# Up-projection phase: in-place Winograd sums on the activation tiles with per-buffer store semaphores, and a new schedule for the down-weight sums and the second-half input load

A Trainium2 kernel in raw Bass, reviewed for correctness before it was run.

## The reference

~~~python
import math
import jax, jax.numpy as jnp
from jax import lax
import numpy as np
D_MODEL = 1024
BATCH = 1
SEQ = 2048
DEPTH = 1
HEAD_DIM = 64
D_DIFF = D_MODEL // 2
D_DIL = D_MODEL - D_DIFF
DIFF_V_DIM = 2 * HEAD_DIM
N_HEADS_DIFF = D_DIFF // DIFF_V_DIM
N_HEADS_DIL = D_DIL // HEAD_DIM
D_MIX = D_DIFF + D_DIL
D_IN = 3 * D_DIFF + 3 * D_DIL
DIL_PATTERNS = ((128, 1), (512, 4), (2048, 16))
DIL_BLOCK = 64
Q_BLOCK = 128
D_FF = 4 * D_MODEL
D_PLE = 256
ROPE_THETA = 10000.0
NORM_EPS = 1e-6
SUBLN_EPS = 1e-5
NEG_INF = -1e30
kernel_name = "hybrid_diffattn_dilated_encoder_layer"
def rms_norm(x, g, eps=NORM_EPS):
    xf = x.astype(jnp.float32)
    y = xf * lax.rsqrt(jnp.mean(xf * xf, axis=-1, keepdims=True) + eps)
    return (y * g.astype(jnp.float32)).astype(x.dtype)
def rope_tables(seq):
    inv = ROPE_THETA ** (-jnp.arange(0, HEAD_DIM, 2, dtype=jnp.float32) / HEAD_DIM)
    ang = jnp.arange(seq, dtype=jnp.float32)[:, None] * inv[None, :]
    return jnp.cos(ang), jnp.sin(ang)
def apply_rope(t, cos, sin):
    t1, t2 = jnp.split(t.astype(jnp.float32), 2, axis=-1)
    out = jnp.concatenate([t1 * cos - t2 * sin, t1 * sin + t2 * cos], axis=-1)
    return out.astype(t.dtype)
def diff_attention(q, k, v, lam, subln_g, lam_init):
    B, H, _, S, Dh = q.shape
    nq = S // Q_BLOCK
    scale = Dh ** -0.5
    qb = q.reshape(B, H, 2, nq, Q_BLOCK, Dh).transpose(3, 0, 1, 2, 4, 5)
    kf = k.astype(jnp.float32)
    vf = v.astype(jnp.float32)
    def block(qblk):
        s = jnp.einsum('bhmqd,bhmkd->bhmqk', qblk.astype(jnp.float32) * scale, kf)
        pr = jax.nn.softmax(s, axis=-1)
        a = pr[:, :, 0] - lam * pr[:, :, 1]
        return jnp.einsum('bhqk,bhkd->bhqd', a, vf)
    o = lax.map(block, qb)
    o = o.transpose(1, 2, 0, 3, 4).reshape(B, H, S, 2 * Dh)
    o = rms_norm(o, subln_g, SUBLN_EPS) * (1.0 - lam_init)
    return o
def dilated_branch(q, k, v, dilation, radius):
    B, H, S, Dh = q.shape
    L = S // dilation
    def split(t):
        return t.reshape(B, H, L, dilation, Dh).transpose(0, 1, 3, 2, 4)
    qs, ks, vs = split(q), split(k), split(v)
    nb = -(-L // DIL_BLOCK)
    Lp = nb * DIL_BLOCK
    qb = jnp.pad(qs, ((0, 0), (0, 0), (0, 0), (0, Lp - L), (0, 0)))
    qb = qb.reshape(B, H, dilation, nb, DIL_BLOCK, Dh)
    def windows(t):
        tp = jnp.pad(t, ((0, 0), (0, 0), (0, 0), (DIL_BLOCK, Lp - L + DIL_BLOCK), (0, 0)))
        tb = tp.reshape(B, H, dilation, nb + 2, DIL_BLOCK, Dh)
        return jnp.concatenate([tb[:, :, :, :-2], tb[:, :, :, 1:-1], tb[:, :, :, 2:]], axis=-2)
    kw, vw = windows(ks), windows(vs)
    s = jnp.einsum('bhrnqd,bhrnkd->bhrnqk', qb.astype(jnp.float32),
                   kw.astype(jnp.float32)) * (Dh ** -0.5)
    a = jnp.arange(DIL_BLOCK)[:, None]
    c = jnp.arange(3 * DIL_BLOCK)[None, :]
    off = c - DIL_BLOCK - a
    kpos = (jnp.arange(nb)[:, None, None] - 1) * DIL_BLOCK + c[None]
    mask = (jnp.abs(off)[None] <= radius) & (kpos >= 0) & (kpos < L)
    s = jnp.where(mask, s, NEG_INF)
    lse = jax.nn.logsumexp(s, axis=-1)
    pr = jnp.exp(s - lse[..., None])
    o = jnp.einsum('bhrnqk,bhrnkd->bhrnqd', pr, vw.astype(jnp.float32))
    o = o.reshape(B, H, dilation, Lp, Dh)[:, :, :, :L]
    lse = lse.reshape(B, H, dilation, Lp)[:, :, :, :L]
    o = o.transpose(0, 1, 3, 2, 4).reshape(B, H, S, Dh)
    lse = lse.transpose(0, 1, 3, 2).reshape(B, H, S)
    return o, lse
def dilated_attention(q, k, v):
    outs, lses = [], []
    for window, dilation in DIL_PATTERNS:
        o, l = dilated_branch(q, k, v, dilation, window // (2 * dilation))
        outs.append(o)
        lses.append(l)
    w = jax.nn.softmax(jnp.stack(lses, axis=0), axis=0)
    return jnp.sum(w[..., None] * jnp.stack(outs, axis=0), axis=0)
def setup_inputs(seed: int = 0) -> dict:
    key = jax.random.key(seed)
    ks = jax.random.split(key, 20)
    f32 = jnp.float32
    nrm = lambda k, shape, s: jax.random.normal(k, shape, f32) * s
    gain = lambda k, shape: 1.0 + 0.05 * jax.random.normal(k, shape, f32)
    return {
        "x": jax.random.normal(ks[0], (BATCH, SEQ, D_MODEL), f32),
        "p": jax.random.normal(ks[1], (DEPTH, BATCH, SEQ, D_PLE), f32),
        "w_in": nrm(ks[2], (DEPTH, D_MODEL, D_IN), D_MODEL ** -0.5),
        "w_out": nrm(ks[3], (DEPTH, D_MIX, D_MODEL), D_MIX ** -0.5),
        "g_mix": gain(ks[4], (DEPTH, D_MODEL)),
        "lambda_q1": nrm(ks[5], (DEPTH, HEAD_DIM), 0.1),
        "lambda_k1": nrm(ks[6], (DEPTH, HEAD_DIM), 0.1),
        "lambda_q2": nrm(ks[7], (DEPTH, HEAD_DIM), 0.1),
        "lambda_k2": nrm(ks[8], (DEPTH, HEAD_DIM), 0.1),
        "g_subln": gain(ks[9], (DEPTH, DIFF_V_DIM)),
        "g_mlp": gain(ks[10], (DEPTH, D_MODEL)),
        "w_up": nrm(ks[11], (DEPTH, D_MODEL, D_FF), D_MODEL ** -0.5),
        "w_down": nrm(ks[12], (DEPTH, D_FF, D_MODEL), 0.5 * D_FF ** -0.5),
        "g_ple": gain(ks[13], (DEPTH, D_MODEL)),
        "w_ple_gate": nrm(ks[14], (DEPTH, D_MODEL, D_MODEL), D_MODEL ** -0.5),
        "w_ple_proj": nrm(ks[15], (DEPTH, D_PLE, D_MODEL), D_PLE ** -0.5),
        "g_final": gain(ks[16], (D_MODEL,)),
    }
def reference(x, p, w_in, w_out, g_mix, lambda_q1, lambda_k1, lambda_q2, lambda_k2, g_subln,
              g_mlp, w_up, w_down, g_ple, w_ple_gate, w_ple_proj, g_final):
    B, S, _ = x.shape
    cos, sin = rope_tables(S)
    splits = [D_DIFF, 2 * D_DIFF, 3 * D_DIFF, 3 * D_DIFF + D_DIL, 3 * D_DIFF + 2 * D_DIL]
    h = x
    for i in range(DEPTH):
        hn = rms_norm(h, g_mix[i])
        proj = hn @ w_in[i]
        qd, kd, vd, qg, kg, vg = jnp.split(proj, splits, axis=-1)
        qd = apply_rope(qd.reshape(B, S, N_HEADS_DIFF, 2, HEAD_DIM).transpose(0, 2, 3, 1, 4), cos, sin)
        kd = apply_rope(kd.reshape(B, S, N_HEADS_DIFF, 2, HEAD_DIM).transpose(0, 2, 3, 1, 4), cos, sin)
        vd = vd.reshape(B, S, N_HEADS_DIFF, DIFF_V_DIM).transpose(0, 2, 1, 3)
        lam_init = 0.8 - 0.6 * math.exp(-0.3 * i)
        lam = (jnp.exp(jnp.sum(lambda_q1[i].astype(jnp.float32) * lambda_k1[i].astype(jnp.float32)))
               - jnp.exp(jnp.sum(lambda_q2[i].astype(jnp.float32) * lambda_k2[i].astype(jnp.float32)))
               + lam_init)
        od = diff_attention(qd, kd, vd, lam, g_subln[i], lam_init)
        od = od.transpose(0, 2, 1, 3).reshape(B, S, D_DIFF)
        qg = apply_rope(qg.reshape(B, S, N_HEADS_DIL, HEAD_DIM).transpose(0, 2, 1, 3), cos, sin)
        kg = apply_rope(kg.reshape(B, S, N_HEADS_DIL, HEAD_DIM).transpose(0, 2, 1, 3), cos, sin)
        vg = vg.reshape(B, S, N_HEADS_DIL, HEAD_DIM).transpose(0, 2, 1, 3)
        og = dilated_attention(qg, kg, vg)
        og = og.transpose(0, 2, 1, 3).reshape(B, S, D_DIL)
        mixed = jnp.concatenate([od, og], axis=-1).astype(h.dtype)
        h = h + mixed @ w_out[i]
        hn = rms_norm(h, g_mlp[i])
        h = h + jnp.square(jax.nn.relu(hn @ w_up[i])) @ w_down[i]
        gate = jax.nn.sigmoid(rms_norm(h, g_ple[i]) @ w_ple_gate[i])
        h = h + gate * (p[i] @ w_ple_proj[i])
    return rms_norm(h, g_final)
_drawn_inputs = setup_inputs
def setup_inputs(seed=0):
    import zlib
    import numpy as np
    out = dict(_drawn_inputs(seed))
    spreads = {}
    factors = {'lambda_q1': 8.0, 'lambda_k2': 3.149, 'g_ple': 7.338}
    for name, (base, spread) in spreads.items():
        noise = np.random.default_rng([zlib.crc32(name.encode()), seed]).standard_normal(out[name].shape)
        drawn = base * np.exp(spread * noise) if base else spread * noise
        out[name] = __import__('jax').numpy.asarray(drawn.astype(out[name].dtype))
    for name, factor in factors.items():
        out[name] = (out[name] * factor).astype(out[name].dtype)
    return out
~~~

## The kernel before

This version passed the check below.

Parts that the change does not touch are left out, as marked.

~~~python
from collections import namedtuple
from contextlib import ExitStack
import numpy as np
import concourse.bass as bass
from concourse import mybir
P = 128
SEQ = 2048
DM = 1024
TILES = SEQ // P
PAIRS = TILES // 2
KC = DM // P
HD = 64
GROUP = 512
MAPS = GROUP // HD
D_FF = 4 * DM
D_PLE = 256
NORM_EPS = 1e-6
SUBLN_EPS = 1e-5
SCALE = HD ** -0.5
NEG = -1e30
PATTERNS = ((128, 1), (512, 4), (2048, 16))
RADIUS = 64
LAM_INIT = 0.8 - 0.6 * 1.0
ALU = mybir.AluOpType
ACT = mybir.ActivationFunctionType
F32 = mybir.dt.float32
F32R = mybir.dt.float32r
AX = mybir.AxisListType
class Kit:
    def __init__(self, nc, dram):
        self.nc, self.dram, self.sems = nc, dram, []
    def sem(self, name):
        self.sems.append(self.nc.alloc_semaphore(name=name))
# ... lines 34 to 45 left out
KB = 1024
def place(kit, name, kb, shape, dt=F32):
    return Places(kit.nc, "", FIXED + int(kb * KB))(name, shape, dt)
FIXED = 6 * KB
# ... lines 50 to 87 left out
def project_phase(kit, block, fixed):
    nc, D = kit.nc, kit.dram
    PW = 2 * P
    V_PAIRS = ((0, 0), (0, 1), (1, 0))
    LAST_V = (1, 1)
    QK_PAIRS = tuple((kind, pair, g) for kind in range(2) for pair in range(2) for g in range(2))
    NV, NQ = len(V_PAIRS), len(QK_PAIRS)
    LAST = NV + NQ
    V_UNITS = NV * TILES
    BLOCKS = SEQ // GROUP
    QK_UNITS = NQ * BLOCKS
    QK_END = V_UNITS + 2 * QK_UNITS
    X_SLOTS, BANKS = 5, 4
    with ExitStack() as mem:
        ps = lambda name, shape: mem.enter_context(nc.psum_tensor("a_" + name, shape, F32))
# ... lines 103 to 454 left out
def differential_phase(kit, block, fixed, project):
    nc, D = kit.nc, kit.dram
    HEADS, VD, KT = MAPS // 2, 2 * HD, SEQ // P
    HALF = SEQ // 2
    STEPS = HEADS * TILES
    UNITS = tuple((m, f) for m in range(2) for f in range(2))
    QT = 4 * P
    RING = 3
    SPLIT = 50
    with ExitStack() as mem:
        ps = lambda name, shape: mem.enter_context(nc.psum_tensor("c_" + name, shape, F32))
# ... lines 466 to 495 left out
        S = {name: kit.sem("c_" + name) for name in names.split()}
# ... lines 497 to 729 left out
def dilated_phase(kit, block, fixed, differ, mix, finished):
    nc, D = kit.nc, kit.dram
    HEADS, NP = MAPS, len(PATTERNS)
    WORK = NP * PAIRS
    EDGE = RADIUS
    VW = 2 * HD + 2
    W1 = HD + 1
    KEYS = P + 2 * RADIUS
    SUB = [TILES // d for _, d in PATTERNS]
    CHUNKS = [n + 1 if n > 1 else 1 for n in SUB]
    BASE = [0, CHUNKS[0], CHUNKS[0] + CHUNKS[1] * PATTERNS[1][1]]
    N_CHUNKS = BASE[2] + CHUNKS[2] * PATTERNS[2][1]
    V_LOADS = [16 * (d + 2 if n > 1 else 1) for (_, d), n in zip(PATTERNS, SUB)]
    STORES = [16 * (d if n > 1 else 1) for (_, d), n in zip(PATTERNS, SUB)]
    with ExitStack() as mem:
        ps = lambda name, shape: mem.enter_context(nc.psum_tensor("b_" + name, shape, F32))
# ... lines 746 to 775 left out
        S = {name: kit.sem("b_" + name) for name in names.split()}
        MASK, EXP, TURN, VALUES, OUT = 1, 2, 3, 4, 5
        LAST = OUT
        TOTAL = HEADS * WORK
# ... lines 780 to 814 left out
        if True:
# ... lines 816 to 960 left out
            def _(pool):
# ... lines 962 to 999 left out
                for h in range(HEADS):
# ... lines 1001 to 1004 left out
                    if h == 1:
                        pool.wait_ge(stored[0], STORES[0] * h)
                        pool.wait_ge(S["exp"], 2 * WORK)
                        pool.wait_ge(S["pv"], WORK)
# ... lines 1009 to 1062 left out
        def wait_stored(sp):
            for p in range(NP):
                sp.wait_ge(stored[p], STORES[p] * HEADS)
            sp.wait_ge(md_stored, sum(STORES))
        def wait_banks(pe):
# ... lines 1068 to 1073 left out
class Mix:
    def __init__(self, kit, fixed):
# ... lines 1076 to 1089 left out
        NP, H = len(PATTERNS), MAPS
# ... lines 1091 to 1095 left out
        with ExitStack() as mem:
            ps = lambda name, shape: mem.enter_context(kit.nc.psum_tensor("d_" + name, shape, F32))
# ... lines 1098 to 1129 left out
    def turn_h(self, pe, t):
        nc, S = self.nc, self.S
        pe.wait_ge(S["hn"], t + 1)
        for b in range(2):
# ... lines 1134 to 1138 left out
            ins.then_inc(S["h_turn"], 1)
    def store_xt(self, sp, t):
        sp.wait_ge(self.S["h_out"], 2 * t + 2)
        sp.dma_start(self.D["xt"][t], self.xt[t % 2][:]).then_inc(self.xt_stored[t % 2], 16)
# ... lines 1143 to 1148 left out
    def wait_products(self, eng, t):
        eng.wait_ge(self.S["acc"], 2 * t + 2)
    def wait_half(self, eng):
        eng.wait_ge(self.S["a_done"], 1)
# ... lines 1153 to 1159 left out
    def square(self, act, t):
        S = self.S
# ... lines 1162 to 1167 left out
    def scale(self, act, t):
        S = self.S
# ... lines 1170 to 1172 left out
    def means(self, dve, t):
# ... lines 1174 to 1177 left out
        self.nc.vector.tensor_scalar(self.mean[:, v], self.ssq[:, v], 1.0 / DM, NORM_EPS,
                                     ALU.mult, ALU.add).then_inc(S["mean"], 1)
    def h_out(self, dve, t):
        if t == 0:
# ... lines 1182 to 1196 left out
    def program(self, block, dilated, up):
        nc, D, S, fixed = self.nc, self.D, self.S, self.fixed
        h, nd, md, mixed = self.h, self.nd, self.md, self.mixed
        NP, H, G = len(PATTERNS), MAPS, 2
        LATER = 8
        @block.sync
        def _(sp):
# ... lines 1204 to 1234 left out
                if t:
                    store_h(t - 1)
                if t >= 2:
                    self.store_xt(sp, t - 2)
                if 4 <= t < 4 + LATER:
                    self.wait_xt(sp, t - 4)
                    up.load_xt(sp, 0, t - 4)
            store_h(TILES - 1)
            self.store_xt(sp, TILES - 2)
            self.store_xt(sp, TILES - 1)
        @block.scalar
        def _(act):
            def m_hi(t, b):
                if t >= 2:
                    act.wait_ge(S["acc"], 2 * (t - 2) + 2)
                act.wait_ge(self.m_turn[b], t + 1)
                nc.scalar.copy(self.mt_hi[t % 2][:, 4 * b:4 * b + 4].rearrange("p c t -> p (c t)"),
                               self.m_turned[:, b]).then_inc(self.m_hi[b], 1)
            def split_b(c):
                act.wait_ge(self.w_in[1], 16)
                nc.scalar.copy(self.wb_hi[:, c], self.wb_raw[:, c]).then_inc(S["wb_hi"], 1)
            def weigh(t):
                act.wait_ge(S["below"], t + 1)
# ... lines 1258 to 1289 left out
        def _(dve):
# ... lines 1291 to 1299 left out
            def merge(t):
# ... lines 1301 to 1314 left out
                nc.vector.tensor_reduce(self.total[:], self.wden[:].rearrange("p k h -> p h k"),
                                        AX.X, ALU.add).then_inc(S["total"], 1)
                dve.wait_ge(S["total"], t + 1)
                nc.vector.reciprocal(self.rtotal[:], self.total[:]).then_inc(S["rtotal"], 1)
# ... lines 1319 to 1327 left out
            def residual(t):
                dve.wait_ge(self.x_in[t % 4], 16 * (t // 4 + 1))
                for g in range(G):
                    dve.wait_ge(S["acc"], 2 * t + g + 1)
                    cols = slice(g * GROUP, (g + 1) * GROUP)
                    nc.vector.tensor_tensor(h[t % 4][:, cols], self.acc[:, t % 2, g], h[t % 4][:, cols],
                                            ALU.add).then_inc(S["h"], 1)
            m_lo(0, 0)
            dilated.last_output(dve)
# ... lines 1337 to 1366 left out
        def _(pool):
            def merge(t):
                first = nd[t % 2][:, :H]
                pool.wait_ge(S["parts"], t + 1)
                nc.gpsimd.tensor_tensor(first, first, nd[t % 2][:, H:2 * H], ALU.add).then_inc(S["two"], 1)
                pool.wait_ge(S["two"], t + 1)
                if t >= 2:
                    pool.wait_ge(self.m_turn[1], t - 1)
                nc.gpsimd.tensor_tensor(mixed[t % 2][:, GROUP:].rearrange("p (h d) -> p h d", d=HD), first,
                                        nd[t % 2][:, 2 * H:], ALU.add).then_inc(S["merged"], 1)
            merge(0)
            merge(1)
# ... lines 1379 to 1390 left out
        def _(pe):
# ... lines 1392 to 1402 left out
            def products(t, g, first, last):
# ... lines 1404 to 1417 left out
                if last == KC:
                    ins.then_inc(S["acc"], 1)
                elif t == TILES - 1 and g == G - 1:
                    ins.then_inc(S["a_done"], 1)
# ... lines 1422 to 1453 left out
class Up:
    STEPS, HALVES, HT = 2 * D_FF // 256, 2, TILES // 2
    FB = STEPS // HALVES
    Q = 7
    def __init__(self, kit, fixed, mix):
# ... lines 1459 to 1464 left out
        self.b_raw = [place(kit, f"e_b_raw{q}", kb + 8, quarter) for q, kb in enumerate(homes)]
        self.a = place(kit, "e_a", 68, [P, KC // 2, 6, P])
        homes = [188.5, 192.5, 196.5, 80, 84, 88, 92]
        self.a_hi = [place(kit, f"e_a_hi{q}", kb, part, F32R) for q, kb in enumerate(homes)]
        self.a_lo = [place(kit, f"e_a_lo{q}", kb + 2, part, F32R) for q, kb in enumerate(homes)]
        self.s4 = place(kit, "e_s4", homes[6] + 2, part)
        self.p1, self.p7, self.u2 = (place(kit, "e_" + n, kb, [P, 512]) for n, kb in (("p1", 120), ("p7", 122), ("u2", 64)))
        self.u21, self.u22, self.u11, self.u12 = (
            place(kit, f"e_u{n}", 112 + 2 * k, [P, 512]) for k, n in enumerate(("21", "22", "11", "12")))
        self.s12 = place(kit, "e_s12", 66, [P, 2, 2, P])
        self.s4u = place(kit, "e_s4u", 200.5, [P, 2, P])
        self.t = [place(kit, f"e_t{k}", 14 * k, [P, 7, 512]) for k in range(2)]
        self.t_in, self.t_sum = kit.sem_pair("e_t_in"), kit.sem_pair("e_t_sum")
        with ExitStack() as mem:
            ps = lambda name, n: mem.enter_context(kit.nc.psum_tensor("e_" + name, [P, n, 512], F32))
            ps("low", 2)
            self.acc = ps("acc", 2)
            self.acc_b = ps("acc_b", 1)
        names = "xt_in a_in stored prod copy a_hi a_lo a_sum b_sum b_t1 b_hi b_lo b_lop y s_sum s_stored t_stored"
        self.S = {name: kit.sem("e_" + name) for name in names.split()}
    POS = (0, 1, 5, 3, 4, 2)
    def half(self, k, j):
        return self.xt[:, j, 4 * k:4 * k + 4]
    def load_xt(self, sp, z, t):
        j, c = t // 4, t % 4
        sp.dma_start(self.xt[:, j, :, c * P:(c + 1) * P], self.D["xt"][z * self.HT + t]).then_inc(self.S["xt_in"], 16)
    def load_a(self, sp, n):
        f = n % self.FB
        if n:
            sp.wait_ge(self.S["a_lo"], self.Q * n)
        for k in range(2):
            sp.dma_start(self.a[:, :, 2 * k:2 * k + 2].rearrange("p c i n -> p c (i n)"),
                         self.D["w_up"][k * 512:(k + 1) * 512, f * 256:(f + 1) * 256].rearrange("(c p) n -> p c n", p=P)
                         ).then_inc(self.S["a_in"], 16)
    def sum_a(self, pool, n):
        nc, S, a = self.nc, self.S, self.a
        pool.wait_ge(S["a_in"], 32 * n + 32)
        nc.gpsimd.tensor_tensor(a[:, :, 4], a[:, :, 1], a[:, :, 3], ALU.add).then_inc(S["a_sum"], 1)
        pool.wait_ge(S["a_sum"], 4 * n + 1)
        nc.gpsimd.tensor_tensor(a[:, :, 1], a[:, :, 0], a[:, :, 1], ALU.subtract).then_inc(S["a_sum"], 1)
        nc.gpsimd.tensor_tensor(a[:, :, 5], a[:, :, 4], a[:, :, 0], ALU.subtract).then_inc(S["a_sum"], 1)
    def sum_s4(self, pool, n):
        S = self.S
        pool.wait_ge(S["a_sum"], 4 * n + 3)
        if n:
            pool.wait_ge(S["prod"], self.Q * n)
        self.nc.gpsimd.tensor_tensor(self.s4[:], self.a[:, :, 2], self.a[:, :, 5], ALU.subtract).then_inc(S["a_sum"], 1)
    def hi_a(self, act, n, q):
        S = self.S
        if q in (0, 3, 5):
            act.wait_ge(S["a_in"], 32 * n + 32)
        else:
            act.wait_ge(S["a_sum"], 4 * n + {1: 2, 2: 3, 4: 1, 6: 4}[q])
        if n:
            act.wait_ge(S["prod"], self.Q * (n - 1) + q + 1)
        raw = self.s4[:] if q == 6 else self.a[:, :, self.POS[q]]
        self.nc.scalar.copy(self.a_hi[q][:], raw).then_inc(S["a_hi"], 1)
    def lo_a(self, dve, n, q):
        S = self.S
        dve.wait_ge(S["a_hi"], self.Q * n + q + 1)
        raw = self.s4[:] if q == 6 else self.a[:, :, self.POS[q]]
        self.nc.vector.tensor_tensor(self.a_lo[q][:], raw, self.a_hi[q][:].bitcast(F32),
                                     ALU.subtract).then_inc(S["a_lo"], 1)
    def free_b(self, eng, z, q):
        eng.wait_ge(self.S["xt_in"], 16 * self.HT * (z + 1))
        if z:
            eng.wait_ge(self.S["prod"], self.Q * (self.FB - 1) + q + 1)
    def add_t3(self, pool, z):
        pool.wait_ge(self.S["xt_in"], 16 * self.HT * (z + 1))
        self.nc.gpsimd.tensor_tensor(self.half(0, 1), self.half(1, 1), self.half(0, 1),
                                     ALU.subtract).then_inc(self.S["b_sum"], 1)
    def add_t2(self, pool, z):
        if z == 0:
            self.mix.wait_half(pool)
        self.free_b(pool, z, 2)
        pool.wait_ge(self.S["b_sum"], 3 * z + 1)
        self.nc.gpsimd.tensor_tensor(self.b_raw[2][:], self.half(0, 1), self.half(0, 0),
                                     ALU.add).then_inc(self.S["b_sum"], 1)
    def add_t4(self, pool, z):
        self.free_b(pool, z, 3)
        pool.wait_ge(self.S["b_sum"], 3 * z + 2)
        self.nc.gpsimd.tensor_tensor(self.b_raw[3][:], self.half(1, 0), self.b_raw[2][:],
                                     ALU.subtract).then_inc(self.S["b_sum"], 1)
    def add_t1(self, dve, z):
        dve.wait_ge(self.S["b_sum"], 3 * z + 2)
        dve.wait_ge(self.S["b_lo"], 5 * z + 1)
        self.nc.vector.tensor_tensor(self.half(0, 0), self.half(1, 1), self.b_raw[2][:],
                                     ALU.subtract).then_inc(self.S["b_t1"], 1)
    def part_b(self, q):
        if q in (0, 4):
# ... lines 1555 to 1562 left out
    def hi_b(self, act, z, q):
        S = self.S
        if q in (1, 2, 3):
            act.wait_ge(S["b_sum"], 3 * z + q)
        elif q == 4:
            act.wait_ge(S["b_t1"], z + 1)
        if z == 0 and q == 6:
            for t in range(TILES - 4, TILES):
                self.mix.wait_normed(act, t)
                self.mix.wait_h(act, t)
        self.free_b(act, z, q)
        self.nc.scalar.copy(self.b_hi[q][:], self.part_b(q)).then_inc(S["b_hi"], 1)
    def lo_b(self, dve, z, q):
        S = self.S
        dve.wait_ge(S["b_hi"], self.Q * z + q + 1)
        if q == 2:
            dve.wait_ge(S["b_sum"], 3 * z + 3)
            dve.wait_ge(S["b_t1"], z + 1)
        self.nc.vector.tensor_tensor(self.b_lo[q][:], self.part_b(q), self.b_hi[q][:].bitcast(F32),
                                     ALU.subtract).then_inc(S["b_lo"], 1)
    def lo_b_first(self, pool, q):
        pool.wait_ge(self.S["b_hi"], q + 1)
        self.nc.gpsimd.tensor_tensor(self.b_lo[q][:], self.part_b(q), self.b_hi[q][:].bitcast(F32),
                                     ALU.subtract).then_inc(self.S["b_lop"], 1)
    def wait_b(self, eng, z, q):
        if z:
            eng.wait_ge(self.S["b_lo"], 5 + q + 1)
        elif q in (3, 6):
            eng.wait_ge(self.S["b_lop"], q // 3)
        else:
            eng.wait_ge(self.S["b_lo"], (1, 2, 3, 0, 4, 5)[q])
    def wait_xt_used(self, eng, z):
        eng.wait_ge(self.S["b_lo"], 5 + self.Q * z)
        eng.wait_ge(self.S["b_lop"], 2)
    def load_t(self, sp, n):
        for i in range(2):
            sp.dma_start(self.t[n % 2][:, 2 * i:2 * i + 2].rearrange("p k d -> p (k d)"),
                         self.D["w_down"][n * 256 + i * P:n * 256 + (i + 1) * P]).then_inc(self.t_in[n % 2], 16)
    def sum_t(self, eng, op, n):
        S, t, done = self.S, self.t[n % 2], self.t_sum[n % 2]
        eng.wait_ge(self.t_in[n % 2], 32 * (n // 2 + 1))
# ... lines 1604 to 1606 left out
        op(t[:, 1], t[:, 3], t[:, 1], ALU.subtract).then_inc(done, 1)
        eng.wait_ge(done, 4 * (n // 2) + 2)
        op(t[:, 6], t[:, 2], t[:, 5], ALU.subtract).then_inc(done, 1)
    def store_t(self, sp, n):
        sp.wait_ge(self.t_sum[n % 2], 4 * (n // 2) + 4)
        t = self.t[n % 2]
        sp.dma_start(self.D["t"][n, :, 0], t[:, 1]).then_inc(self.S["t_stored"], 16)
        sp.dma_start(self.D["t"][n, :, 1:], t[:, 4:]).then_inc(self.S["t_stored"], 16)
    def sum_s(self, pool, n, j):
        nc, S = self.nc, self.S
        u1 = (self.u11, self.u12)[j][:].rearrange("p (i k t) -> p i k t", i=2, k=2)
        u2 = (self.u21, self.u22)[j][:].rearrange("p (i k t) -> p i k t", i=2, k=2)
        pool.wait_ge(S["y"], 7 * n + 6 + j)
        if 2 * n + j:
            pool.wait_ge(S["s_stored"], 32 * (2 * n + j))
        base = 8 * n + 4 * j
        nc.gpsimd.tensor_tensor(self.s12[:, :, 0], u1[:, :, 1], u2[:, :, 1], ALU.add).then_inc(S["s_sum"], 1)
        pool.wait_ge(S["s_sum"], base + 1)
        nc.gpsimd.tensor_tensor(self.s12[:, :, 1], self.s12[:, :, 0], u1[:, :, 0], ALU.subtract).then_inc(S["s_sum"], 1)
        nc.gpsimd.tensor_tensor(u1[:, :, 1], u1[:, :, 0], u1[:, :, 1], ALU.subtract).then_inc(S["s_sum"], 1)
        pool.wait_ge(S["s_sum"], base + 2)
        nc.gpsimd.tensor_tensor(self.s4u[:], u2[:, :, 0], self.s12[:, :, 1], ALU.subtract).then_inc(S["s_sum"], 1)
    def wait_product(self, eng, q):
        eng.wait_ge(self.S["prod"], self.Q * (self.STEPS - 1) + q + 1)
    def wait_parts(self, eng):
        eng.wait_ge(self.S["a_lo"], self.Q * self.STEPS)
    def wait_y(self, eng, k):
        eng.wait_ge(self.S["y"], 7 * (self.STEPS - 1) + k)
    def wait_last(self, eng):
        eng.wait_ge(self.S["copy"], 4 * self.STEPS)
    def wait_stored(self, eng):
        eng.wait_ge(self.S["stored"], 64 * self.STEPS)
        eng.wait_ge(self.S["s_stored"], 64 * self.STEPS)
    def wait_t(self, eng):
        eng.wait_ge(self.S["t_stored"], 32 * self.FB)
    def program(self, block, down):
        mix = self.mix
        nc, S, Q, FB, STEPS, HT = self.nc, self.S, self.Q, self.FB, self.STEPS, self.HT
        FIRST_T = range(FB + 2, FB + 2 + FB // 2)
        @block.sync
        def _(sp):
            def pairs(n, j, first, last):
                z, f = divmod(n, FB)
                return self.D["u"][f, :, 4 * z + 2 * j:4 * z + 2 * j + 2, first:last]
            def store_2(n, j, u, y):
                sp.wait_ge(S["y"], 7 * n + y)
                sp.dma_start(pairs(n, j, 2, 4), u[:].rearrange("p (i k t) -> p i k t", i=2, k=2)).then_inc(S["stored"], 16)
            def store_1(n, j, u):
                sp.wait_ge(S["s_sum"], 8 * n + 4 * j + 3)
                sp.dma_start(pairs(n, j, 0, 2), u[:].rearrange("p (i k t) -> p i k t", i=2, k=2)).then_inc(S["stored"], 16)
                sp.dma_start(pairs(n, j, 4, 6), self.s12[:]).then_inc(S["s_stored"], 16)
                sp.wait_ge(S["s_sum"], 8 * n + 4 * j + 4)
                sp.dma_start(pairs(n, j, 6, 7).rearrange("p i k t -> p i (k t)"), self.s4u[:]).then_inc(S["s_stored"], 16)
            for n in range(STEPS - 1):
                self.load_a(sp, n + 1)
                if n == FB + 1:
                    self.wait_xt_used(sp, 1)
                if n in FIRST_T:
                    m = 2 * (n - FIRST_T[0])
                    if m:
                        sp.wait_ge(S["t_stored"], 32 * m)
                    self.load_t(sp, m)
                    self.load_t(sp, m + 1)
                if n == FIRST_T[-1] + 1:
                    self.wait_t(sp)
                    down.load_w(sp, 0, 0)
                    down.load_w(sp, 0, 1)
                if n:
                    store_1(n - 1, 1, self.u12)
                store_2(n, 0, self.u21, 2)
                store_2(n, 1, self.u22, 4)
                if n in FIRST_T:
                    self.store_t(sp, m)
                    self.store_t(sp, m + 1)
                store_1(n, 0, self.u11)
                if n == 1:
                    for t in range(HT, TILES):
                        mix.wait_xt(sp, t)
                    self.wait_xt_used(sp, 0)
                    for t in range(HT):
                        self.load_xt(sp, 1, t)
            n = STEPS - 1
            store_1(n - 1, 1, self.u12)
            self.wait_parts(sp)
            down.load_u(sp, 0, 0)
            self.wait_product(sp, 0)
            down.load_w(sp, 0, 2)
            down.load_u(sp, 0, 1)
            self.wait_product(sp, 1)
            down.load_w(sp, 0, 3)
            self.wait_product(sp, 2)
            down.load_u(sp, 0, 2)
            down.load_w(sp, 0, 4)
            store_2(n, 0, self.u21, 2)
            self.wait_product(sp, 3)
            down.load_w(sp, 0, 5)
            store_2(n, 1, self.u22, 4)
            self.wait_product(sp, 4)
            down.load_w(sp, 0, 6)
            down.load_u(sp, 0, 3)
            self.wait_product(sp, 5)
            for t in range(4):
                down.load_h(sp, 0, t)
            store_1(n, 0, self.u11)
            self.wait_product(sp, 6)
            down.load_u(sp, 0, 4)
            store_1(n, 1, self.u12)
            self.wait_last(sp)
            for t in range(4, HT):
                down.load_h(sp, 0, t)
            self.wait_stored(sp)
            down.load_u(sp, 0, 5)
            down.load_u(sp, 0, 6)
        @block.scalar
        def _(act):
            def copy(n, k, q, out, acc, used):
                act.wait_ge(S["prod"], Q * n + q + 1)
                if n:
                    act.wait_ge(S["y"], 7 * (n - 1) + used)
                nc.scalar.copy(out[:], acc).then_inc(S["copy"], 1)
            def relu(n):
                act.wait_ge(S["prod"], Q * n + Q)
                if n:
                    act.wait_ge(S["stored"], 64 * n)
                    act.wait_ge(S["s_sum"], 8 * n)
                else:
                    mix.wait_xt(act, TILES - 1)
                nc.scalar.activation(self.u12[:], self.acc[:, n % 2], ACT.Relu).then_inc(S["copy"], 1)
            for n in range(STEPS):
                a, c = self.acc[:, n % 2], self.acc[:, 1 - n % 2]
                switch = n + 1 == FB
                if n == 0:
                    mix.wait_products(act, TILES - 1)
                    self.hi_a(act, 0, 3)
# ... lines 1741 to 1749 left out
                if n == 0:
                    self.hi_a(act, 0, 6)
                    self.hi_b(act, 0, 4)
                if switch:
                    self.hi_b(act, 1, 1)
                copy(n, 3, 2, self.u2, a, 1)
                if n == 0:
                    self.hi_b(act, 0, 5)
                    self.hi_b(act, 0, 6)
                if n == FIRST_T[-1] + 2:
                    down.hi_w(act, 0, 0)
                    down.hi_w(act, 0, 1)
                if n + 1 == STEPS:
                    down.begin_scalar(act)
                if n + 1 < STEPS:
                    self.hi_a(act, n + 1, 0)
                    for q in range(1, Q - 1):
                        self.hi_a(act, n + 1, q)
                if switch:
                    self.hi_b(act, 1, 2)
                relu(n)
                if n + 1 < STEPS:
                    self.hi_a(act, n + 1, Q - 1)
                if switch:
                    for q in range(3, Q):
                        self.hi_b(act, 1, q)
        @block.vector
        def _(dve):
            def y(n, k, q, out, acc, part, copied):
                dve.wait_ge(S["prod"], Q * n + q + 1)
                dve.wait_ge(S["copy"], 4 * n + copied)
                if n:
                    dve.wait_ge(S["stored"], 64 * n)
                    dve.wait_ge(S["s_sum"], 8 * n)
                nc.vector.tensor_tensor(out[:], acc, part[:], ALU.add).then_inc(S["y"], 1)
                dve.wait_ge(S["y"], 7 * n + k)
                nc.vector.scalar_tensor_tensor(out=out[:], in0=out[:], scalar=0.0, in1=out[:], op0=ALU.max,
                                               op1=ALU.mult).then_inc(S["y"], 1)
            def square(n):
                dve.wait_ge(S["copy"], 4 * n + 4)
                nc.vector.tensor_tensor(self.u12[:], self.u12[:], self.u12[:], ALU.mult).then_inc(S["y"], 1)
            for n in range(STEPS):
                a, c = self.acc[:, n % 2], self.acc[:, 1 - n % 2]
# ... lines 1793 to 1795 left out
                    mix.means(dve, TILES - 1)
                    for q in range(3, Q):
                        self.lo_a(dve, 0, q)
                    self.lo_b(dve, 0, 4)
                    self.lo_b(dve, 0, 5)
                    mix.wait_xt(dve, TILES - 2)
                if switch:
                    self.lo_b(dve, 1, 0)
                    self.lo_b(dve, 1, 1)
                y(n, 1, 3, self.u21, c, self.u2, 3)
                y(n, 3, 4, self.u22, a, self.p7, 2)
                if n == 0:
                    mix.h_out(dve, TILES - 1)
                    mix.wait_xt(dve, TILES - 1)
                if n == 0:
                    y(n, 5, 5, self.u11, self.acc_b[:, 0], self.p1, 1)
                if n + 1 < STEPS:
                    for q in range(2):
                        self.lo_a(dve, n + 1, q)
                if switch:
                    self.add_t1(dve, 1)
                if n:
                    y(n, 5, 5, self.u11, self.acc_b[:, 0], self.p1, 1)
                if n + 1 < STEPS:
                    for q in range(2, 6):
                        self.lo_a(dve, n + 1, q)
                square(n)
                if switch:
                    self.lo_b(dve, 1, 2)
                    self.lo_b(dve, 1, 3)
                if n + 1 < STEPS:
                    self.lo_a(dve, n + 1, Q - 1)
                if n in FIRST_T:
                    self.sum_t(dve, nc.vector.tensor_tensor, 2 * (n - FIRST_T[0]) + 1)
                if n == FIRST_T[-1] + 2:
                    down.lo_w(dve, 0, 0)
                    down.lo_w(dve, 0, 1)
                if switch:
                    for q in range(4, Q):
                        self.lo_b(dve, 1, q)
        @block.gpsimd
        def _(pool):
            self.lo_b_first(pool, 3)
            mix.root(pool, TILES - 1)
            mix.wait_products(pool, TILES - 1)
            self.sum_s4(pool, 0)
            self.lo_b_first(pool, 6)
            for n in range(STEPS):
                if n + 1 == FB:
                    self.add_t2(pool, 1)
                    self.add_t4(pool, 1)
                if n + 1 < STEPS:
                    self.sum_a(pool, n + 1)
                else:
                    down.begin_pool(pool)
                if n == 4:
                    self.add_t3(pool, 1)
                if n in FIRST_T:
                    self.sum_t(pool, nc.gpsimd.tensor_tensor, 2 * (n - FIRST_T[0]))
                self.sum_s(pool, n, 0)
                if n + 1 < STEPS:
                    self.sum_s4(pool, n + 1)
                self.sum_s(pool, n, 1)
        @block.tensor
        def _(pe):
            def product(n, q):
                z = n // FB
                out = (self.acc[:, n % 2], self.acc[:, 1 - n % 2], self.acc[:, n % 2], self.acc[:, 1 - n % 2],
                       self.acc[:, n % 2], self.acc_b[:, 0], self.acc[:, n % 2])[q]
                pe.wait_ge(S["a_lo"], Q * n + q + 1)
                if n % FB == 0:
                    self.wait_b(pe, z, q)
                if q == 0 and n:
                    pe.wait_ge(S["y"], 7 * (n - 1) + 1)
                if q == 1 and n:
                    pe.wait_ge(S["copy"], 4 * (n - 1) + 4)
                if q == 2:
                    pe.wait_ge(S["copy"], 4 * n + 1)
                if q == 3:
                    pe.wait_ge(S["copy"], 4 * n + 2)
                if q == 4:
                    pe.wait_ge(S["copy"], 4 * n + 3)
                if q == 5 and n:
                    pe.wait_ge(S["y"], 7 * (n - 1) + 5)
# ... lines 1880 to 1884 left out
                for c in range(KC // 2):
                    ins = matmul3(nc, out, self.a_hi[q][:, c], self.a_lo[q][:, c], self.b_hi[q][:, c],
                                  self.b_lo[q][:, c], first and c == 0, c == KC // 2 - 1, not first)
                ins.then_inc(S["prod"], 1)
            for n in range(STEPS):
                for q in range(Q):
                    product(n, q)
                    if n == 0 and q == 1:
                        mix.turn_h(pe, TILES - 1)
class Down:
    HALVES, HT, FG = 2, TILES // 2, D_FF // 1024
    GROUPS = HALVES * FG
    DPS = GROUPS * 2
    Q, J = 7, 4
    POS = (0, 1, 5, 3, 4, 2, 6)
    def __init__(self, kit, fixed, mix, up):
        self.nc, self.D, self.fixed, self.mix, self.up = kit.nc, kit.dram, fixed, mix, up
        J = self.J
        homes = (0, 16, 32, 48, 124.25, 140.25, 156.25)
        self.w_raw = [place(kit, f"h_w_raw{q}", kb, [P, J, 512]) for q, kb in enumerate(homes)]
        self.w_lo = [place(kit, f"h_w_lo{q}", kb, [P, J, 512], F32R) for q, kb in enumerate(homes)]
        self.w_hi = [place(kit, f"h_w_hi{q}", kb + 8, [P, J, 512], F32R) for q, kb in enumerate(homes)]
        homes = ((68, 72), (76, 188.5), (192.5, 196.5), (80, 84), (88, 92), (112, 116), (120, 64))
        self.u_raw = [[place(kit, f"h_u_raw{q}_{s}", kb, [P, J, P]) for s, kb in enumerate(h)] for q, h in enumerate(homes)]
# ... lines 1909 to 1912 left out
        with ExitStack() as mem:
            ps = lambda name: mem.enter_context(kit.nc.psum_tensor("h_" + name, [P, 512], F32))
# ... lines 1915 to 1938 left out
    def hi_w(self, act, r, q):
        s, before = self.loads(r, q)
        act.wait_ge(self.w_in[s], 16 * before + 16)
        self.nc.scalar.copy(self.w_hi[q][:], self.w_raw[q][:]).then_inc(self.S["w_hi"], 1)
    def lo_w(self, dve, r, q):
        dve.wait_ge(self.S["w_hi"], self.Q * r + q + 1)
# ... lines 1945 to 1956 left out
    def hi_u(self, act, k, q, s):
        n, before = self.loads(k, q)
        act.wait_ge(self.u_in[n], 32 * before + 32)
        self.nc.scalar.copy(self.u_hi[q][s][:], self.u_raw[q][s][:]).then_inc(self.S["u_hi"], 1)
    def lo_u(self, pool, k, q, s):
        pool.wait_ge(self.S["u_hi"], 14 * k + 2 * q + s + 1)
# ... lines 1963 to 1969 left out
    def store_h(self, sp, z, t):
        n = z * self.HT + t
        sp.dma_start(self.D["h2"][n * P:(n + 1) * P], self.h[t][:]).then_inc(self.stored[n // 2], 16)
    def wait_stored(self, eng, n):
        eng.wait_ge(self.stored[n // 2], 32)
    def wait_product(self, eng, k, q, s):
        eng.wait_ge(self.S["prod"], 14 * k + 2 * q + s + 1)
    def wait_sums(self, eng, k, q, s):
        eng.wait_ge(self.S["h"], 14 * k + 2 * q + s + 1)
# ... lines 1979 to 1988 left out
    def program(self, block, gate):
        nc, S, Q, J, up = self.nc, self.S, self.Q, self.J, self.up
        FG, GROUPS, DPS, HT = self.FG, self.GROUPS, self.DPS, self.HT
# ... lines 1992 to 2028 left out
        def _(dve):
            def add(k, q, s):
                c, a, b = self.acc[s]
                if k % 2:
# ... lines 2033 to 2036 left out
                z, step = divmod(k, 2 * FG)
                dve.wait_ge(S["prod"], 14 * k + 2 * q + s + 1)
                if step < 2 and q == 0:
                    dve.wait_ge(self.h_in[pair], 32 * (z + 1))
# ... lines 2041 to 2044 left out
                tile = self.h[2 * pair + i][:, j * 512:(j + 1) * 512]
                nc.vector.tensor_tensor(tile, bank[:], tile, ALU.add).then_inc(S["h"], 1)
            for k in range(DPS):
                r = k // 2
# ... lines 2049 to 2070 left out
        def _(pe):
            def product(k, q, s):
# ... lines 2073 to 2097 left out
                for j in range(J):
                    ins = matmul3(nc, out[:], self.u_hi[q][s][:, j], self.u_lo[q][s][:, j],
                                  self.w_hi[q][:, j], self.w_lo[q][:, j], q in (0, 1, 5) and j == 0, j == J - 1,
                                  q not in (0, 1, 5))
                ins.then_inc(S["prod"], 1)
            for k in range(DPS):
                for q in range(Q):
# ... lines 2105 to 2108 left out
class Gate:
    def __init__(self, kit, fixed, down):
        self.nc, self.D, self.fixed, self.down = kit.nc, kit.dram, fixed, down
        G, PC = 2, D_PLE // P
# ... lines 2113 to 2132 left out
        with ExitStack() as mem:
            ps = lambda name, shape: mem.enter_context(kit.nc.psum_tensor("f_" + name, shape, F32))
# ... lines 2135 to 2225 left out
    def program(self, block):
        nc, D, S, fixed, down = self.nc, self.D, self.S, self.fixed, self.down
        G, PC = 2, D_PLE // P
        LAST = down.DPS - 1
# ... lines 2230 to 2418 left out
def shape_constants():
# ... lines 2420 to 2422 left out
    rot = np.stack([np.tile(cos.T, (4, 1)), np.tile(sin.T, (4, 1))], 1)
# ... lines 2424 to 2429 left out
INPUTS = {
# ... lines 2431 to 2435 left out
def kernel(**inputs):
# ... lines 2437 to 2446 left out
    for name, a in arrays.items():
        dram[name[:-5]] = nc.dram_tensor(name, a.shape, F32, kind="ExternalInput").ap()
    dram["out"] = nc.dram_tensor("out_dram", (SEQ, DM), F32, kind="ExternalOutput").ap()
# ... lines 2450 to 2461 left out
    ]:
        dram[name] = nc.dram_tensor("s_" + name, shape, dt).ap()
# ... lines 2464 to 2467 left out
~~~

## The change

The change removes serialisation on stores in the up phase. The activation sums S1 and S4 are formed in place in the `u2` tiles once their raw values are stored, only S2 keeps its own small buffer per `j`, and each buffer gets its own store semaphore instead of the shared `stored` and `s_stored`. The down-weight sums are spread one per step over two windows, steps 2–8 and 18–26, all on the vector engine, so that they borrow the `xt` region before and after the second half of `xt` is loaded. The last `store_xt` moves behind the next weight load, and `Down.POS` follows the new order of the stored parts.

~~~diff
--- before.py
+++ after.py
@@ -1240,9 +1240,8 @@
                     self.wait_xt(sp, t - 4)
                     up.load_xt(sp, 0, t - 4)
             store_h(TILES - 1)
             self.store_xt(sp, TILES - 2)
-            self.store_xt(sp, TILES - 1)
         @block.scalar
         def _(act):
             def m_hi(t, b):
                 if t >= 2:
@@ -1470,18 +1469,18 @@
         self.s4 = place(kit, "e_s4", homes[6] + 2, part)
         self.p1, self.p7, self.u2 = (place(kit, "e_" + n, kb, [P, 512]) for n, kb in (("p1", 120), ("p7", 122), ("u2", 64)))
         self.u21, self.u22, self.u11, self.u12 = (
             place(kit, f"e_u{n}", 112 + 2 * k, [P, 512]) for k, n in enumerate(("21", "22", "11", "12")))
-        self.s12 = place(kit, "e_s12", 66, [P, 2, 2, P])
-        self.s4u = place(kit, "e_s4u", 200.5, [P, 2, P])
+        self.s2 = [place(kit, f"e_s2_{j}", 66 + j, [P, 2, P]) for j in range(2)]
+        self.stored_1, self.stored_2, self.stored_s = (kit.sem_pair("e_stored_" + n) for n in ("1", "2", "s"))
         self.t = [place(kit, f"e_t{k}", 14 * k, [P, 7, 512]) for k in range(2)]
         self.t_in, self.t_sum = kit.sem_pair("e_t_in"), kit.sem_pair("e_t_sum")
         with ExitStack() as mem:
             ps = lambda name, n: mem.enter_context(kit.nc.psum_tensor("e_" + name, [P, n, 512], F32))
             ps("low", 2)
             self.acc = ps("acc", 2)
             self.acc_b = ps("acc_b", 1)
-        names = "xt_in a_in stored prod copy a_hi a_lo a_sum b_sum b_t1 b_hi b_lo b_lop y s_sum s_stored t_stored"
+        names = "xt_in a_in prod copy a_hi a_lo a_sum b_sum b_t1 b_hi b_lo b_lop y s_sum t_stored"
         self.S = {name: kit.sem("e_" + name) for name in names.split()}
     POS = (0, 1, 5, 3, 4, 2)
     def half(self, k, j):
         return self.xt[:, j, 4 * k:4 * k + 4]
@@ -1612,21 +1611,22 @@
         t = self.t[n % 2]
         sp.dma_start(self.D["t"][n, :, 0], t[:, 1]).then_inc(self.S["t_stored"], 16)
         sp.dma_start(self.D["t"][n, :, 1:], t[:, 4:]).then_inc(self.S["t_stored"], 16)
     def sum_s(self, pool, n, j):
-        nc, S = self.nc, self.S
+        nc, S, s2 = self.nc, self.S, self.s2[j]
         u1 = (self.u11, self.u12)[j][:].rearrange("p (i k t) -> p i k t", i=2, k=2)
         u2 = (self.u21, self.u22)[j][:].rearrange("p (i k t) -> p i k t", i=2, k=2)
         pool.wait_ge(S["y"], 7 * n + 6 + j)
-        if 2 * n + j:
-            pool.wait_ge(S["s_stored"], 32 * (2 * n + j))
+        pool.wait_ge(self.stored_2[j], 32 * n + 16)
+        if n:
+            pool.wait_ge(self.stored_s[j], 16 * n)
         base = 8 * n + 4 * j
-        nc.gpsimd.tensor_tensor(self.s12[:, :, 0], u1[:, :, 1], u2[:, :, 1], ALU.add).then_inc(S["s_sum"], 1)
+        nc.gpsimd.tensor_tensor(u2[:, :, 1], u1[:, :, 1], u2[:, :, 1], ALU.add).then_inc(S["s_sum"], 1)
         pool.wait_ge(S["s_sum"], base + 1)
-        nc.gpsimd.tensor_tensor(self.s12[:, :, 1], self.s12[:, :, 0], u1[:, :, 0], ALU.subtract).then_inc(S["s_sum"], 1)
+        nc.gpsimd.tensor_tensor(s2[:], u2[:, :, 1], u1[:, :, 0], ALU.subtract).then_inc(S["s_sum"], 1)
         nc.gpsimd.tensor_tensor(u1[:, :, 1], u1[:, :, 0], u1[:, :, 1], ALU.subtract).then_inc(S["s_sum"], 1)
         pool.wait_ge(S["s_sum"], base + 2)
-        nc.gpsimd.tensor_tensor(self.s4u[:], u2[:, :, 0], self.s12[:, :, 1], ALU.subtract).then_inc(S["s_sum"], 1)
+        nc.gpsimd.tensor_tensor(u2[:, :, 0], u2[:, :, 0], s2[:], ALU.subtract).then_inc(S["s_sum"], 1)
     def wait_product(self, eng, q):
         eng.wait_ge(self.S["prod"], self.Q * (self.STEPS - 1) + q + 1)
     def wait_parts(self, eng):
         eng.wait_ge(self.S["a_lo"], self.Q * self.STEPS)
@@ -1634,60 +1634,68 @@
         eng.wait_ge(self.S["y"], 7 * (self.STEPS - 1) + k)
     def wait_last(self, eng):
         eng.wait_ge(self.S["copy"], 4 * self.STEPS)
     def wait_stored(self, eng):
-        eng.wait_ge(self.S["stored"], 64 * self.STEPS)
-        eng.wait_ge(self.S["s_stored"], 64 * self.STEPS)
+        for j in range(2):
+            eng.wait_ge(self.stored_1[j], 16 * self.STEPS)
+            eng.wait_ge(self.stored_2[j], 32 * self.STEPS)
+            eng.wait_ge(self.stored_s[j], 16 * self.STEPS)
     def wait_t(self, eng):
         eng.wait_ge(self.S["t_stored"], 32 * self.FB)
     def program(self, block, down):
         mix = self.mix
         nc, S, Q, FB, STEPS, HT = self.nc, self.S, self.Q, self.FB, self.STEPS, self.HT
-        FIRST_T = range(FB + 2, FB + 2 + FB // 2)
+        T_STEPS = [*range(2, 9), *range(FB + 2, FB + 11)]
         @block.sync
         def _(sp):
             def pairs(n, j, first, last):
                 z, f = divmod(n, FB)
                 return self.D["u"][f, :, 4 * z + 2 * j:4 * z + 2 * j + 2, first:last]
             def store_2(n, j, u, y):
                 sp.wait_ge(S["y"], 7 * n + y)
-                sp.dma_start(pairs(n, j, 2, 4), u[:].rearrange("p (i k t) -> p i k t", i=2, k=2)).then_inc(S["stored"], 16)
-            def store_1(n, j, u):
-                sp.wait_ge(S["s_sum"], 8 * n + 4 * j + 3)
-                sp.dma_start(pairs(n, j, 0, 2), u[:].rearrange("p (i k t) -> p i k t", i=2, k=2)).then_inc(S["stored"], 16)
-                sp.dma_start(pairs(n, j, 4, 6), self.s12[:]).then_inc(S["s_stored"], 16)
+                sp.dma_start(pairs(n, j, 2, 4), u[:].rearrange("p (i k t) -> p i k t", i=2, k=2)
+                             ).then_inc(self.stored_2[j], 16)
+            def store_1(n, j, u1, u2):
                 sp.wait_ge(S["s_sum"], 8 * n + 4 * j + 4)
-                sp.dma_start(pairs(n, j, 6, 7).rearrange("p i k t -> p i (k t)"), self.s4u[:]).then_inc(S["s_stored"], 16)
+                sp.dma_start(pairs(n, j, 0, 2), u1[:].rearrange("p (i k t) -> p i k t", i=2, k=2)
+                             ).then_inc(self.stored_1[j], 16)
+                sp.dma_start(pairs(n, j, 4, 6), u2[:].rearrange("p (i k t) -> p i k t", i=2, k=2)
+                             ).then_inc(self.stored_2[j], 16)
+                sp.dma_start(pairs(n, j, 6, 7).rearrange("p i k t -> p i (k t)"), self.s2[j][:]
+                             ).then_inc(self.stored_s[j], 16)
             for n in range(STEPS - 1):
                 self.load_a(sp, n + 1)
-                if n == FB + 1:
+                if n == 0:
+                    mix.store_xt(sp, TILES - 1)
+                if n == FB + 2:
                     self.wait_xt_used(sp, 1)
-                if n in FIRST_T:
-                    m = 2 * (n - FIRST_T[0])
-                    if m:
-                        sp.wait_ge(S["t_stored"], 32 * m)
+                if n in T_STEPS:
+                    m = T_STEPS.index(n)
+                    if m >= 2:
+                        sp.wait_ge(S["t_stored"], 32 * (m - 1))
+                    if m == 0:
+                        self.wait_xt_used(sp, 0)
                     self.load_t(sp, m)
-                    self.load_t(sp, m + 1)
-                if n == FIRST_T[-1] + 1:
+                if n == T_STEPS[-1] + 2:
                     self.wait_t(sp)
                     down.load_w(sp, 0, 0)
                     down.load_w(sp, 0, 1)
                 if n:
-                    store_1(n - 1, 1, self.u12)
+                    store_1(n - 1, 1, self.u12, self.u22)
+                if n - 1 in T_STEPS:
+                    self.store_t(sp, T_STEPS.index(n - 1))
+                if n in range(10, 14):
+                    if n == 10:
+                        sp.wait_ge(S["t_stored"], 32 * T_STEPS.index(FB + 2))
+                        for t in range(HT, TILES):
+                            mix.wait_xt(sp, t)
+                    for t in (2 * (n - 10), 2 * (n - 10) + 1):
+                        self.load_xt(sp, 1, t)
                 store_2(n, 0, self.u21, 2)
                 store_2(n, 1, self.u22, 4)
-                if n in FIRST_T:
-                    self.store_t(sp, m)
-                    self.store_t(sp, m + 1)
-                store_1(n, 0, self.u11)
-                if n == 1:
-                    for t in range(HT, TILES):
-                        mix.wait_xt(sp, t)
-                    self.wait_xt_used(sp, 0)
-                    for t in range(HT):
-                        self.load_xt(sp, 1, t)
+                store_1(n, 0, self.u11, self.u21)
             n = STEPS - 1
-            store_1(n - 1, 1, self.u12)
+            store_1(n - 1, 1, self.u12, self.u22)
             self.wait_parts(sp)
             down.load_u(sp, 0, 0)
             self.wait_product(sp, 0)
             down.load_w(sp, 0, 2)
@@ -1706,12 +1714,12 @@
             down.load_u(sp, 0, 3)
             self.wait_product(sp, 5)
             for t in range(4):
                 down.load_h(sp, 0, t)
-            store_1(n, 0, self.u11)
+            store_1(n, 0, self.u11, self.u21)
             self.wait_product(sp, 6)
             down.load_u(sp, 0, 4)
-            store_1(n, 1, self.u12)
+            store_1(n, 1, self.u12, self.u22)
             self.wait_last(sp)
             for t in range(4, HT):
                 down.load_h(sp, 0, t)
             self.wait_stored(sp)
@@ -1726,10 +1734,9 @@
                 nc.scalar.copy(out[:], acc).then_inc(S["copy"], 1)
             def relu(n):
                 act.wait_ge(S["prod"], Q * n + Q)
                 if n:
-                    act.wait_ge(S["stored"], 64 * n)
-                    act.wait_ge(S["s_sum"], 8 * n)
+                    act.wait_ge(self.stored_1[1], 16 * n)
                 else:
                     mix.wait_xt(act, TILES - 1)
                 nc.scalar.activation(self.u12[:], self.acc[:, n % 2], ACT.Relu).then_inc(S["copy"], 1)
             for n in range(STEPS):
@@ -1755,9 +1762,9 @@
                 copy(n, 3, 2, self.u2, a, 1)
                 if n == 0:
                     self.hi_b(act, 0, 5)
                     self.hi_b(act, 0, 6)
-                if n == FIRST_T[-1] + 2:
+                if n == T_STEPS[-1] + 3:
                     down.hi_w(act, 0, 0)
                     down.hi_w(act, 0, 1)
                 if n + 1 == STEPS:
                     down.begin_scalar(act)
@@ -1774,14 +1781,13 @@
                     for q in range(3, Q):
                         self.hi_b(act, 1, q)
         @block.vector
         def _(dve):
-            def y(n, k, q, out, acc, part, copied):
+            def y(n, k, q, out, acc, part, copied, stored, times):
                 dve.wait_ge(S["prod"], Q * n + q + 1)
                 dve.wait_ge(S["copy"], 4 * n + copied)
                 if n:
-                    dve.wait_ge(S["stored"], 64 * n)
-                    dve.wait_ge(S["s_sum"], 8 * n)
+                    dve.wait_ge(stored, times * n)
                 nc.vector.tensor_tensor(out[:], acc, part[:], ALU.add).then_inc(S["y"], 1)
                 dve.wait_ge(S["y"], 7 * n + k)
                 nc.vector.scalar_tensor_tensor(out=out[:], in0=out[:], scalar=0.0, in1=out[:], op0=ALU.max,
                                                op1=ALU.mult).then_inc(S["y"], 1)
@@ -1801,22 +1807,22 @@
                     mix.wait_xt(dve, TILES - 2)
                 if switch:
                     self.lo_b(dve, 1, 0)
                     self.lo_b(dve, 1, 1)
-                y(n, 1, 3, self.u21, c, self.u2, 3)
-                y(n, 3, 4, self.u22, a, self.p7, 2)
+                y(n, 1, 3, self.u21, c, self.u2, 3, self.stored_2[0], 32)
+                y(n, 3, 4, self.u22, a, self.p7, 2, self.stored_2[1], 32)
                 if n == 0:
                     mix.h_out(dve, TILES - 1)
                     mix.wait_xt(dve, TILES - 1)
                 if n == 0:
-                    y(n, 5, 5, self.u11, self.acc_b[:, 0], self.p1, 1)
+                    y(n, 5, 5, self.u11, self.acc_b[:, 0], self.p1, 1, self.stored_1[0], 16)
                 if n + 1 < STEPS:
                     for q in range(2):
                         self.lo_a(dve, n + 1, q)
                 if switch:
                     self.add_t1(dve, 1)
                 if n:
-                    y(n, 5, 5, self.u11, self.acc_b[:, 0], self.p1, 1)
+                    y(n, 5, 5, self.u11, self.acc_b[:, 0], self.p1, 1, self.stored_1[0], 16)
                 if n + 1 < STEPS:
                     for q in range(2, 6):
                         self.lo_a(dve, n + 1, q)
                 square(n)
@@ -1824,11 +1830,11 @@
                     self.lo_b(dve, 1, 2)
                     self.lo_b(dve, 1, 3)
                 if n + 1 < STEPS:
                     self.lo_a(dve, n + 1, Q - 1)
-                if n in FIRST_T:
-                    self.sum_t(dve, nc.vector.tensor_tensor, 2 * (n - FIRST_T[0]) + 1)
-                if n == FIRST_T[-1] + 2:
+                if n in T_STEPS:
+                    self.sum_t(dve, nc.vector.tensor_tensor, T_STEPS.index(n))
+                if n == T_STEPS[-1] + 3:
                     down.lo_w(dve, 0, 0)
                     down.lo_w(dve, 0, 1)
                 if switch:
                     for q in range(4, Q):
@@ -1847,12 +1853,10 @@
                 if n + 1 < STEPS:
                     self.sum_a(pool, n + 1)
                 else:
                     down.begin_pool(pool)
-                if n == 4:
+                if n == 14:
                     self.add_t3(pool, 1)
-                if n in FIRST_T:
-                    self.sum_t(pool, nc.gpsimd.tensor_tensor, 2 * (n - FIRST_T[0]))
                 self.sum_s(pool, n, 0)
                 if n + 1 < STEPS:
                     self.sum_s4(pool, n + 1)
                 self.sum_s(pool, n, 1)
@@ -1895,9 +1899,9 @@
     HALVES, HT, FG = 2, TILES // 2, D_FF // 1024
     GROUPS = HALVES * FG
     DPS = GROUPS * 2
     Q, J = 7, 4
-    POS = (0, 1, 5, 3, 4, 2, 6)
+    POS = (0, 1, 6, 3, 5, 2, 4)
     def __init__(self, kit, fixed, mix, up):
         self.nc, self.D, self.fixed, self.mix, self.up = kit.nc, kit.dram, fixed, mix, up
         J = self.J
         homes = (0, 16, 32, 48, 124.25, 140.25, 156.25)
~~~

## The check

The check is the build for the chip, then a run in the instruction-level simulator with its race detector on. The run must end, and the outputs must be finite and agree with the reference within bounds. The ways it can end:

A. it passes
B. a data race: two accesses to the same memory (SBUF, PSUM or DRAM) that nothing orders, a PSUM bank conflict among them
C. a semaphore race: a wait that different increments can meet, or an increment or clear that is not ordered with a wait and can change what the wait sees
D. deadlock or hang: instructions wait on each other for ever, whether the build finds the cycle, the simulator stops, or the run times out
E. NaN or inf turns up in an output or on the way
F. wrong values: finite, but they differ from the reference by more than the check allows
G. a read of memory that was never written or still holds another tile's data, or an access out of bounds
H. the build refuses the kernel: no space, an operand or instruction that the hardware rules do not allow, or a check of the builder such as low-precision accumulation
I. the chip stops the program with an error

## The review, before the run

Constants: `STEPS` = 32, `FB` = 16, `Q` = 7, `HT` = 8. `T_STEPS` is 2..8 and 18..26, which is 7 + 9 = 16 entries, one per down-weight block.

**`u21`/`u22`, now changed in place.** The vector engine writes them in `y`, the first store reads them, the pool overwrites them, and the second store reads them again.
- The pool waits `self.stored_2[j], 32 * n + 16`, which only `store_2(n, j)` can supply.
- The second store waits `s_sum` 8n+4j+4, so all four pool operations are done.
- The next `y` waits 32·(n+1), which covers both stores.

**`u11`/`u12`.** `y(n, 5, …)` waits `stored_1[0]` ≥ 16n and `relu` waits `stored_1[1]` ≥ 16n. That store is issued after the fourth sum, so dropping `s_sum >= 8 * n` loses no ordering with the pool.

**`s2[j]`.** Each is 1 KB, at 66 and 67, exactly where the 2 KB `s12` was. The pool waits `stored_s[j]` ≥ 16n before rewriting it.

**Inside `sum_s`.** S1 is awaited at base+1 before S2 reads it and before `u1[:, :, 1]` is overwritten. S4 waits base+2. S2 and S3 both follow base+1, and the pool finishes its instructions in order, as in the passing version.

**Layout.** The stored order was S1, S2, S4 at 4, 5, 6 and is now S4, S1, S2. The q = 2, 4, 6 entries of `POS` move from 5, 4, 6 to 6, 5, 4, so each still finds S2, S1, S4. The arithmetic is unchanged.

**`t` over `xt`.** `t` takes 0–28 KB. The other homes leave 0–32 KB for `xt`.
- Block 0 is loaded at step 2 after `wait_xt_used(sp, 0)`, the guard that used to protect the second `xt` load.
- `load_xt(1, …)` at steps 10–13 follows `t_stored` ≥ 32·7 = 224. `store_t(6)` is issued at step 9, so the sum can be reached.
- Step 18 waits `wait_xt_used(sp, 1)` (`b_lo` ≥ 12, reached at step 15) before block 7.
- `store_t(15)` is issued at step 27 and `wait_t` (512) stands at step 28. `hi_w`/`lo_w` follow at step 29.

**`t_stored` counts.** When block m ≥ 2 is loaded in a run of adjacent steps, exactly m−1 stores have been issued, and 32·(m−1) is awaited. At step 18 the wait is 192 while the count is already 224. Blocks 5 and 6 may have had stores in flight together, but the same queue waited for all of them at step 10. `t_in` and `t_sum` alternate by parity, and a reload follows the store of the same buffer.

**Deadlock.**
- `load_a(n+1)` needs `lo_a(n, 6)`, which belongs to vector step n−1. Its stores come from sync steps up to n−1.
- `sum_t` at step n needs a load issued early in sync step n. Its sum is only awaited, by `store_t`, in sync step n+1.
- `add_t3` at pool step 14 needs loads issued by sync step 13.
- At step 0, `load_a(1)` needs `a_lo` 7, finished before `mix.h_out(dve, TILES - 1)`. `store_xt(15)` then runs before the vector and scalar engines need `wait_xt` 15.
- In the last step `store_2(31, j)` precedes both `store_1` calls, so the pool's new waits can be met.

**Handover to Down.** `wait_stored` totals 16·32, 32·32 and 16·32 per `j`, matching the stores. It precedes the loads over 64–68 and 112–124. Earlier `load_u` calls read the first blocks of `u`. Their completion reaches sync through `a_lo` 224 and `s_sum` of step 30.

**Least trusted.** The `t_stored` wait of 192 at step 18, if the semaphore check ignores the earlier wait of 224. After it come hidden lines that might still name `FIRST_T`, `s12` or `stored`, and the net four extra semaphores against the 256 the Trainium skill's overview page gives per core, of which some are reserved.

A 85%, B 4%, C 3%, D 3%, E 0.5%, F 2%, G 0.5%, H 1.5%, I 0.5%

Forecast: A

## The result

The version passed the check. It also gave the right result on a Trainium2 chip.

## Why

The version passed the check and gave the right result on a Trainium2 chip. No run with a part left out is shown, so every slip described below is reasoning and was not run.

**`u21` and `u22` changed in place.** These tiles are now written by the vector engine, stored raw, overwritten by the pool and stored again. Three changed waits, beside the unchanged waits on `y`, order the chain.
- The pool waits on `pool.wait_ge(self.stored_2[j], 32 * n + 16)`. When it waits, at most 2n+1 stores on that semaphore can have been issued, because the next one needs the pool's own sums. The value therefore means that all of them have landed.
- `store_1` now waits only on `S["s_sum"], 8 * n + 4 * j + 4`. The old code sent `u1` and `s12` at +3. At +3, the new store of `u2` could read `u2[:, :, 0]` while the fourth sum still writes it.
- The next `y` waits `32 * n` for `u21` and `u22`, and `16 * n` on `stored_1[0]` for `u11`. The store of `u11` follows the fourth sum of its own `j`, so what the dropped `s_sum >= 8 * n` wait did for that tile is still done. `relu` has the same cover through `stored_1[1]`.

Without the 32n+16 wait, the pool could overwrite raw values that the first store is still reading.

**The stored order.** Slots 4, 5 and 6 of `u` held S1, S2 and S4. They now hold S4, S1 and S2, since `u2` goes out whole as slots 4 and 5 and `s2[j]` as slot 6. `POS = (0, 1, 6, 3, 5, 2, 4)` moves q = 2, 4, 6 to match. With the old tuple, the products would use the wrong operands and give finite wrong values.

**`t` inside the `xt` region.** Sync lets go of the region in this order:
- `wait_xt_used(sp, 0)` stands before block 0 is loaded at step 2.
- Seven blocks run at steps 2–8, and the last `store_t` of that window is issued at step 9.
- Step 10 waits `32 * T_STEPS.index(FB + 2)` = 224 before the second `xt` load.
- `wait_xt_used(sp, 1)` stands at step 18, before block 7.
- `wait_t` (512) stands at step 28, before `down.load_w`. The last `store_t` is issued at step 27.

Within a window, block m waits `32 * (m - 1)` from m = 2 on, which is every store issued so far. At step 18 the wait is only 192, but the same queue already waited for 224 at step 10.

**`add_t3`.** It moved from pool step 4 to step 14, and it had to. On the pool, `add_t3` stands before `sum_s(n, 0)`. On sync, `store_1(4, 0)` stands in step 4, ahead of the `xt` loads in steps 10–13. Left at step 4, the pool would wait for loads that sync issues later, and sync would wait in `store_1` for sums that the pool issues later.

**`store_xt(TILES - 1)`.** It now follows `load_a(1)` at step 0. That load waits for `a_lo` 7, and the vector engine issues `lo_a(0, 6)` before its wait for the last `xt` tile. `relu(0)` waits for the same store, but no `hi_a` of step 0, which `lo_a` needs, comes after `relu(0)` in the scalar order.

**Not settled.** The address of `xt`, the body of `load_u` and part of `sum_t` are left out. That `t` meets no live tile beside `xt`, and that early `load_u` calls read only finished blocks, rests on the pass. No timing is shown.

## On a chip

The chip run gave the right result, so the remaining doubt is DMA timing that one run need not exercise. The Trainium skill's page "DMA: Bandwidth & Descriptors" says that two DMAs in flight on one semaphore can let a partial count pass. By the code, `stored_2[j]` is waited to its full issued count before each reuse, and `t_stored` is too, except for the 192 at step 18 that the earlier 224 covers.

## The review in hindsight

The forecast was right. The deciding step was to trace `u21` and `u22` through all four accesses and to check that 32n+16 is a value "which only `store_2(n, j)` can supply", together with the next `y` waiting for both stores.

The second deciding step was to match slots 4, 5 and 6 against `POS`, where a mismatch would be a fault that no ordering check reports. Counting `t_stored` by blocks issued, together with the two `wait_xt_used` guards, covered the reuse of `xt`.

The place it trusted least, the wait of 192 at step 18, held. Its own remark that the queue had waited for 224 at step 10 was the answer.

One line leans on something not proved there: "the pool finishes its instructions in order". The wait for base+2 can stand for the second sum only if the third does not increment first. The earlier version had the same order of operations and passed, so the support is fair but inherited.

The deadlock list treats `add_t3` only at its new step. Working out what step 4 would have done shows why the move was needed.

## What to carry to other kernels

When scratch copies are replaced by sums in place, list every write, read and store of the tile in order, and check that each wait value on a store semaphore equals the total issued so far on that semaphore, or that an earlier wait in the same queue covers the difference, or that the stores beyond it are issued only after those it counts have landed. When stored parts change slots, check the reader's index table by name, since a mismatch there can give finite wrong values and no race. When a load moves later in one queue, find every consumer's wait on it in the other queues, and check that the loading queue does not first wait on that consumer or on work queued behind it; if it does, move the consumer too, or put the load ahead of that wait.
